# A change to a kernel

A Trainium2 kernel in Tile. Each change is traced through the code before it is run; then its result is given, and at the end why.

## The inputs

From the reference program:

~~~python
D_MODEL = 1024
BATCH = 1
SEQ = 1024
DEPTH = 2
GRID_W = 64
CTX_LEN = 256
W_CONV = D_MODEL
W_LRU = D_MODEL
W_EVEN = W_CONV + W_LRU
N_LRU_HEADS = 8
LRU_HEAD_DIM = W_LRU // N_LRU_HEADS
CONV_WIDTH = 31
CONV_PAD = (15, 15)
SHORT_CONV_WIDTH = 4
SHORT_CONV_PAD = (2, 1)
LRU_C = 8.0
W_POOL = 2 * D_MODEL
POOL_WINDOWS = (2, 4, 8, 16)
N_POOL_GROUPS = len(POOL_WINDOWS)
POOL_GROUP_DIM = W_POOL // N_POOL_GROUPS
N_EVEN = (DEPTH + 1) // 2
N_ODD = DEPTH // 2
RMS_EPS = 1e-6
LN_EPS = 1e-5
kernel_name = "hybrid_conv_rglru_pool_prefix_dit"
_drawn_inputs = setup_inputs
def setup_inputs(seed: int = 0) -> dict:
    key = jax.random.key(seed)
    ks = jax.random.split(key, 32)
    f32 = jnp.float32
    def nrm(k, shape, s):
        return s * jax.random.normal(k, shape, f32)
    ua = jax.random.uniform(ks[20], (N_EVEN, 2, W_LRU), f32, 0.9, 0.999)
    pa = ua ** (1.0 / LRU_C)
    lam = jnp.log(pa) - jnp.log1p(-pa)
    return {
        "x": nrm(ks[0], (BATCH, SEQ, D_MODEL), 1.0),
        "c": nrm(ks[1], (BATCH, D_MODEL), 1.0),
        "ctx": nrm(ks[2], (BATCH, CTX_LEN, D_MODEL), 1.0),
        "c_ctx": nrm(ks[3], (D_MODEL,), 1.0),
        "norm_g": 1.0 + nrm(ks[4], (DEPTH, D_MODEL), 0.1),
        "mod_w": nrm(ks[5], (DEPTH, D_MODEL, 3 * D_MODEL), 0.5 * D_MODEL ** -0.5),
        "mod_b": nrm(ks[6], (DEPTH, 3 * D_MODEL), 0.02),
        "ev_w_in": nrm(ks[7], (N_EVEN, D_MODEL, 3 * W_CONV + 2 * W_LRU), D_MODEL ** -0.5),
        "ev_conv_w": nrm(ks[8], (N_EVEN, CONV_WIDTH, W_CONV), CONV_WIDTH ** -0.5),
        "ev_conv_b": nrm(ks[9], (N_EVEN, W_CONV), 0.02),
        "ev_ln_g": 1.0 + nrm(ks[10], (N_EVEN, W_CONV), 0.1),
        "ev_ln_b": nrm(ks[11], (N_EVEN, W_CONV), 0.02),
        "ev_sconv_w": nrm(ks[12], (N_EVEN, SHORT_CONV_WIDTH, W_LRU), SHORT_CONV_WIDTH ** -0.5),
        "ev_sconv_b": nrm(ks[13], (N_EVEN, W_LRU), 0.02),
        "ev_w_r": nrm(ks[14], (N_EVEN, 2, N_LRU_HEADS, LRU_HEAD_DIM, LRU_HEAD_DIM), LRU_HEAD_DIM ** -0.5),
        "ev_b_r": nrm(ks[15], (N_EVEN, 2, W_LRU), 0.02),
        "ev_w_i": nrm(ks[16], (N_EVEN, 2, N_LRU_HEADS, LRU_HEAD_DIM, LRU_HEAD_DIM), LRU_HEAD_DIM ** -0.5),
        "ev_b_i": nrm(ks[17], (N_EVEN, 2, W_LRU), 0.02),
        "ev_lam": lam,
        "ev_w_out": nrm(ks[18], (N_EVEN, W_EVEN, D_MODEL), W_EVEN ** -0.5),
        "od_w_in": nrm(ks[21], (N_ODD, D_MODEL, 2 * W_POOL), D_MODEL ** -0.5),
        "od_w_grp": nrm(ks[22], (N_ODD, N_POOL_GROUPS, POOL_GROUP_DIM, POOL_GROUP_DIM), POOL_GROUP_DIM ** -0.5),
        "od_scale": 1.0 + nrm(ks[23], (N_ODD, W_POOL), 0.1),
        "od_w_out": nrm(ks[24], (N_ODD, W_POOL, D_MODEL), W_POOL ** -0.5),
        "final_g": 1.0 + nrm(ks[25], (D_MODEL,), 0.1),
    }
def setup_inputs(seed=0):
    import zlib
    import numpy as np
    out = dict(_drawn_inputs(seed))
    spreads = {}
    factors = {'ctx': 9.584,
     'ev_conv_b': 8.0,
     'ev_ln_g': 6.256,
     'ev_ln_b': 32.485,
     'ev_b_r': 51.438,
     'ev_b_i': 25.016,
     'od_scale': 3.492}
    for name, (base, spread) in spreads.items():
        noise = np.random.default_rng([zlib.crc32(name.encode()), seed]).standard_normal(out[name].shape)
        drawn = base * np.exp(spread * noise) if base else spread * noise
        out[name] = __import__('jax').numpy.asarray(drawn.astype(out[name].dtype))
    for name, factor in factors.items():
        out[name] = (out[name] * factor).astype(out[name].dtype)
    return out
~~~

## The kernel

This version passes the check below. Parts that the changes do not touch are left out, as marked.

~~~python
from contextlib import ExitStack
import numpy as np
import concourse.bass as bass
import concourse.tile as tile
from concourse import mybir
from concourse._compat import with_exitstack
F32 = mybir.dt.float32
F32R = mybir.dt.float32r
AF = mybir.ActivationFunctionType
ALU = mybir.AluOpType
PSUM = bass.MemoryType.PSUM
P = 128
S = 1024
C = 256
E = C + S
D = 1024
KT = D // P
H = 512
HALF = (slice(0, H), slice(H, S))
ROW = 64
WINDOWS = (2, 4, 8, 16)
PADW = 8
PW = ROW + 2 * PADW
NR = H // ROW
O_CONVW = 0
O_CONVB = O_CONVW + KT * 31
O_LNG = O_CONVB + KT
O_L4 = O_LNG + KT
O_SCW = O_L4 + KT
O_SCB = O_SCW + KT * 4
O_BR = O_SCB + KT
O_BI = O_BR + 2 * KT
O_LAM = O_BI + 2 * KT
O_NG = O_LAM + 2 * KT
O_MB = O_NG + 2 * KT
O_OS = O_MB + 2 * 3 * KT
O_FG = O_OS + 2 * KT
N_SM = O_FG + KT
BOPS = ("b11", "t2", "b21", "t1", "t3", "t4", "b22")
@with_exitstack
def body(ctx, tc, xT, ctxT, cc, modT, win, gw, wout, wu, grp, wg, wo1, small, edge, ident, outT):
    nc = tc.nc
    mult, add, sub = ALU.mult, ALU.add, ALU.subtract
    base = ctx.enter_context(tc.tile_pool(name="base", bufs=1))
    dpool = ctx.enter_context(tc.tile_pool(name="dpool", bufs=16))
    xpool = ctx.enter_context(tc.tile_pool(name="xpool", bufs=KT))
    wpool = ctx.enter_context(tc.tile_pool(name="wpool", bufs=2))
    tpool = ctx.enter_context(tc.tile_pool(name="tpool", bufs=4))
    apool = ctx.enter_context(tc.tile_pool(name="apool", bufs=2))
    pm = ctx.enter_context(tc.tile_pool(name="pm", bufs=4, space=PSUM))
    pc = ctx.enter_context(tc.tile_pool(name="pc", bufs=2, space=PSUM))
    dram = ctx.enter_context(tc.tile_pool(name="dram", bufs=1, space=bass.MemoryType.DRAM))
    wfold = [dram.tile([4, P, KT, P], F32, tag=f"wfold{g}", name=f"wfold{g}") for g in range(4)]
    yb_raw = [dram.tile([P, S], F32, tag=f"yb_raw{j}", name=f"yb_raw{j}") for j in range(KT)]
    y_raw = [{n: dram.tile([P, 2 * S], F32, tag=f"y_{n}_{p}", name=f"y_{n}_{p}") for n in BOPS} for p in range(2)]
    x1_part = [dram.tile([P, S], F32, tag=f"x1_part{j}", name=f"x1_part{j}") for j in range(KT)]
    def dtile(name, dt=F32):
        return dpool.tile([P, S], dt, tag="d", name=name)
    def xtile(name, dt=F32):
        return xpool.tile([P, S], dt, tag="x", name=name)
    def ttile(name):
        return tpool.tile([P, H], F32, tag="t", name=name)
    def atile(name):
        return apool.tile([P, NR * PW], F32, tag="acc", name=name)
    def psum(name):
        return pm.tile([P, H], F32, tag="mm", name=name)
    def split(src, hi, lo, eng):
        return (nc.scalar.copy(hi, src),
                eng.tensor_tensor(out=lo, in0=src, in1=hi.bitcast(F32), op=sub))
    def wload(src, name, eng, n=D, out=None):
        raw = wpool.tile([P, n], F32, tag="wr", name=f"wr_{name}")
        nc.sync.dma_start(raw, src)
        if out is None:
            hi = wpool.tile([P, n], F32R, tag="wh", name=f"wh_{name}")
            lo = wpool.tile([P, n], F32R, tag="wl", name=f"wl_{name}")
        else:
            hi, lo = out(f"wh_{name}", F32R), out(f"wl_{name}", F32R)
        split(raw, hi, lo, eng)
        return hi, lo
    def mm3(ps, w, xs, cols, ks=KT):
        hi, lo = w
        xh, xl = xs
        for k in range(ks):
            kc = slice(k * P, (k + 1) * P)
            nc.tensor.matmul(ps, hi[:, kc], xh[k][:, cols], start=(k == 0), stop=False)
            nc.tensor.matmul(ps, hi[:, kc], xl[k][:, cols], start=False, stop=False)
            nc.tensor.matmul(ps, lo[:, kc], xh[k][:, cols], start=False, stop=(k == ks - 1))
    sm = base.tile([P, N_SM], F32, name="sm")
    nc.sync.dma_start(sm, small)
    eg = base.tile([P, 4 * 16], F32, name="eg")
    nc.sync.dma_start(eg, edge)
    def col(o, n=1):
        return sm[:, o : o + n]
    ones = base.tile([P, P], F32, name="ones")
    nc.vector.memset(ones, 1.0 / D)
    eps_r = base.tile([P, 1], F32, name="eps_r")
    nc.vector.memset(eps_r, 1e-6)
    eps_l = base.tile([P, 1], F32, name="eps_l")
    nc.vector.memset(eps_l, 1e-5)
    tiny = base.tile([P, 1], F32, name="tiny")
    nc.vector.memset(tiny, 1e-34)
    NL = 2 * KT
    lam = col(O_LAM, NL)
    chalf = base.tile([P, NL], F32, name="chalf")
    cneg = base.tile([P, NL], F32, name="cneg")
    sa = base.tile([P, NL], F32, name="sa")
    sb = base.tile([P, NL], F32, name="sb")
    sz = base.tile([P, NL], F32, name="sz")
    nc.scalar.activation(sa, lam, AF.Abs)
    nc.scalar.activation(sa, sa, AF.Exp, scale=-1.0)
    nc.vector.tensor_scalar(out=sb, in0=sa, scalar1=2.0, scalar2=None, op0=add)
    nc.vector.reciprocal(sb, sb)
    nc.vector.tensor_tensor(out=sz, in0=sa, in1=sb, op=mult)
    nc.vector.tensor_tensor(out=sb, in0=sz, in1=sz, op=mult)
    nc.vector.memset(sa, 1.0 / 17.0)
    for n in range(7, -1, -1):
        nc.vector.tensor_tensor(out=sa, in0=sa, in1=sb, op=mult)
        nc.vector.tensor_scalar(out=sa, in0=sa, scalar1=1.0 / (2 * n + 1), scalar2=None, op0=add)
    nc.vector.tensor_tensor(out=sa, in0=sa, in1=sz, op=mult)
    nc.vector.tensor_scalar(out=sb, in0=lam, scalar1=-1.0, scalar2=0.0, op0=mult, op1=ALU.max)
    nc.vector.scalar_tensor_tensor(out=sa, in0=sa, scalar=2.0, in1=sb, op0=mult, op1=add)
    nc.vector.tensor_scalar(out=chalf, in0=sa, scalar1=4.0, scalar2=None, op0=mult)
    nc.vector.tensor_scalar(out=cneg, in0=sa, scalar1=-8.0, scalar2=None, op0=mult)
    def rstd(acc, eps, name):
        n = acc.shape[-1]
        ps = pc.tile([P, S], F32, tag="cv", name=f"ms_{name}")
        nc.tensor.matmul(ps[:, :n], ones, acc, start=True, stop=True)
        rt = ttile(f"sq_{name}")
        nc.scalar.activation(rt[:, :n], ps[:, :n], AF.Sqrt, bias=eps)
        nc.vector.reciprocal(acc, rt[:, :n])
    m0 = base.tile([P, 2, 3 * KT], F32, name="m0")
    a0 = base.tile([P, 2, KT], F32, name="a0")
    m1 = base.tile([P, 1, 3 * KT], F32, name="m1")
    a1 = base.tile([P, 1, KT], F32, name="a1")
    def mod_tile(t, l, m, raw, vecs, junk):
        for i, vec in enumerate(vecs):
            nc.vector.scalar_tensor_tensor(out=junk, in0=raw, scalar=1.0, in1=vec,
                                           op0=mult, op1=mult, accum_out=t[:, i, m : m + 1])
        n = len(vecs)
        v = t[:, :n, m]
        nc.vector.tensor_tensor(out=v, in0=v, in1=col(O_MB + l * 3 * KT + m).to_broadcast([P, n]), op=add)
    def mod_scale(t, a, l, k):
        n = t.shape[1]
        nc.vector.scalar_tensor_tensor(out=a[:, :, k], in0=t[:, :, KT + k], scalar=1.0,
                                       in1=col(O_NG + l * KT + k).to_broadcast([P, n]), op0=add, op1=mult)
    def load_c(i, t, part=slice(0, D)):
        nc.sync.dma_start(t, cc[i, part].partition_broadcast(P))
        nc.scalar.activation(t, t, AF.Silu)
    def fold(g, raw_tile, out_tile, g_tile=None, w_tile=None):
        g_tile = g_tile or dtile
        gh, gl = [], []
        for i in range(2):
            raw = raw_tile(f"graw_{g}_{i}")
            nc.sync.dma_start(raw, grp[g, i])
            th = g_tile(f"gh_{g}_{i}", F32R)
            tl = g_tile(f"gl_{g}_{i}", F32R)
            split(raw, th, tl, nc.vector)
            gh += [th[:, 0:H], th[:, H:D]]
            gl += [tl[:, 0:H], tl[:, H:D]]
        yield
        if w_tile is not None:
            ws = [wload(wu[g, kp], f"wu_{g}_{kp}", nc.gpsimd, out=w_tile[kp]) for kp in range(KT // 2)]
            yield
        for kp in range(KT // 2):
            wh, wl = wload(wu[g, kp], f"wu_{g}_{kp}", nc.gpsimd) if w_tile is None else ws[kp]
            o = None
            for s in range(2):
                ps = psum(f"fold_{g}_{kp}_{s}")
                for i in range(4):
                    kc = slice(i * 2 * P + s * P, i * 2 * P + (s + 1) * P)
                    nc.tensor.matmul(ps, wh[:, kc], gh[i], start=(i == 0), stop=False)
                    nc.tensor.matmul(ps, wh[:, kc], gl[i], start=False, stop=False)
                    nc.tensor.matmul(ps, wl[:, kc], gh[i], start=False, stop=(i == 3))
                dst = wfold[g][:, :, 2 * kp : 2 * kp + 2, :]
                if out_tile is None:
                    o = vtile(f"fo_{g}_{kp}_{s}")
                    nc.scalar.copy(o, ps)
                    nc.scalar.dma_start(dst[:, :, s, :].rearrange("m p c -> p m c"),
                                      o.rearrange("p (m c) -> p m c", c=P))
                    continue
                if s == 0:
                    o = out_tile(f"fo_{g}_{kp}")
                nc.scalar.copy(o.rearrange("p (m s c) -> p s m c", s=2, c=P)[:, s],
                               ps.rearrange("p (m c) -> p m c", c=P))
            if out_tile is not None:
                nc.sync.dma_start(dst.rearrange("m p s c -> p m (s c)"),
                                  o.rearrange("p (m c) -> p m c", c=2 * P))
            yield
    cpool = tc.alloc_tile_pool(name="cpool", bufs=1)
    cL = cpool.tile([P, D], F32, name="cL")
    hh, hl, ch, cl = [], [], [], []
    with ExitStack() as sctx:
        fpool = sctx.enter_context(tc.tile_pool(name="fpool", bufs=3))
        mpool = sctx.enter_context(tc.tile_pool(name="mpool", bufs=4))
        spool = sctx.enter_context(tc.tile_pool(name="spool", bufs=1))
        def rawm(name):
            return mpool.tile([P, D], F32, tag="m", name=name)
        def fo_tile(name):
            return fpool.tile([P, D], F32, tag="fo", name=name)
        folds = (u for g in range(2) for u in fold(g, rawm, fo_tile))
        def fold_some(n):
            for _ in range(n):
                next(folds, None)
        cC = spool.tile([P, D], F32, name="cC")
        cx = [spool.tile([P, D], F32, name=f"cx_{i}") for i in range(2)]
        xs = []
        acc = [atile("ssq0"), atile("ssq1")]
        accc = spool.tile([P, C], F32, name="ssqc")
        def sumsq(acc_, v, n, first, name):
            if first:
                nc.scalar.activation(acc_[:, :n], v, AF.Square)
            else:
                q = ttile(name)
                nc.scalar.activation(q[:, :n], v, AF.Square)
                nc.gpsimd.tensor_tensor(out=acc_[:, :n], in0=acc_[:, :n], in1=q[:, :n], op=add)
        junk = spool.tile([P, D], F32, name="junk")
        def modulation(k):
            for m in (k, KT + k):
                raw = rawm(f"mod0_{m}")
                nc.sync.dma_start(raw, modT[0, m])
                mod_tile(m0, 0, m, raw, (cL, cC), junk)
            mod_scale(m0, a0, 0, k)
        cth = [cpool.tile([P, D], F32R, name=f"cth{i}") for i in range(2)]
        ctl = [cpool.tile([P, D], F32R, name=f"ctl{i}") for i in range(2)]
        def modulate(k):
            t = xs[k]
            for h in range(2):
                nc.vector.tensor_tensor(out=t[:, HALF[h]], in0=t[:, HALF[h]], in1=acc[h][:, :H], op=mult)
            nc.scalar.activation(t, t, AF.Identity, bias=m0[:, 0, k : k + 1], scale=a0[:, 0, k : k + 1])
            th, tl = dtile(f"h0h_{k}", F32R), dtile(f"h0l_{k}", F32R)
            split(t, th, tl, nc.vector)
            hh.append(th)
            hl.append(tl)
            i, q4 = k // 4, k % 4
            cs = slice(q4 * C, (q4 + 1) * C)
            nc.gpsimd.tensor_scalar(out=cx[i][:, cs], in0=cx[i][:, cs], scalar1=a0[:, 1, k : k + 1],
                                    scalar2=m0[:, 1, k : k + 1], op0=mult, op1=add)
            ch.append(cth[i][:, cs])
            cl.append(ctl[i][:, cs])
            if q4 == 3:
                split(cx[i], cth[i], ctl[i], nc.gpsimd)
        fold_some(2)
        load_c(0, cL)
        load_c(1, cC)
        for k in range(KT):
            t = xtile(f"x_{k}")
            nc.sync.dma_start(t, xT[k])
            xs.append(t)
            for h in range(2):
                sumsq(acc[h], t[:, HALF[h]], H, k == 0, f"xsq_{k}_{h}")
            if k % 2:
                modulation(k // 2)
                fold_some(1)
        for h in range(2):
            rstd(acc[h][:, :H], eps_r, f"x{h}")
        for i in range(2):
            nc.sync.dma_start(cx[i].rearrange("p (k n) -> p k n", n=C),
                              ctxT[4 * i : 4 * i + 4].rearrange("k p n -> p k n"))
            for q4 in range(4):
                sumsq(accc, cx[i][:, q4 * C : (q4 + 1) * C], C, i + q4 == 0, f"csq_{i}_{q4}")
        rstd(accc, eps_r, "c")
        for i in range(2):
            v = cx[i].rearrange("p (k n) -> p k n", n=C)
            nc.vector.tensor_tensor(out=v, in0=v, in1=accc.unsqueeze(1).to_broadcast([P, 4, C]), op=mult)
        for k in range(KT):
            if k < KT // 2:
                modulation(KT // 2 + k)
            modulate(k)
            fold_some(1)
    with ExitStack() as actx:
        upool = actx.enter_context(tc.tile_pool(name="upool", bufs=4, reuse_waits="tile"))
        lpool = actx.enter_context(tc.tile_pool(name="lpool", bufs=6, reuse_waits="tile"))
        def utile(name, dt=F32):
            return upool.tile([P, E], dt, tag="u", name=name)
        def ltile(name, dt=F32):
            return lpool.tile([P, E], dt, tag="l", name=name)
        def recurrence(j, uc, gates):
            rs, ius, ats = gates[0::2], gates[1::2], []
            for d in range(2):
                cd = d * KT + j
                at = ltile(f"a{j}_{d}")
                ats.append(at)
                nc.scalar.activation(at, rs[d], AF.Exp, scale=cneg[:, cd : cd + 1])
                th = nc.scalar.activation(rs[d], rs[d], AF.Tanh, scale=chalf[:, cd : cd + 1])
                nc.gpsimd.tensor_tensor(out=ius[d], in0=ius[d], in1=uc, op=mult)
            for d in range(2):
                r, iu, at = rs[d], ius[d], ats[d]
                with tc.issue_after(th.ins):
                    nc.scalar.activation(r, r, AF.Sqrt, bias=tiny)
                nc.gpsimd.tensor_tensor(out=iu, in0=iu, in1=r, op=mult)
                nc.vector.scalar_tensor_tensor(out=iu, in0=at, scalar=1.0, in1=iu, op0=add, op1=mult)
# ... lines 292 to 302 left out
            nc.gpsimd.tensor_tensor(out=hs[:, C:], in0=hs[:, C:], in1=ius[1][:, C:], op=add)
            nc.sync.dma_start(yb_raw[j], hs[:, C:])
            m = 2 * KT + j
            raw = ltile(f"mod0_{m}")
            nc.sync.dma_start(raw[:, :D], modT[0, m])
            mod_tile(m0, 0, m, raw[:, :D], (cL,), raw[:, :D])
        state = None
        us = []
        def project_xb(j):
            w = wload(win[3 * KT + j], f"xb{j}", nc.gpsimd)
            xb = utile(f"xb{j}")
            for h in range(2):
                ps = psum(f"xb{j}_{h}")
                mm3(ps, w, (hh, hl), HALF[h])
                nc.scalar.copy(xb[:, C + h * H : C + (h + 1) * H], ps)
            ps = psum(f"xbc{j}")
            mm3(ps[:, :C], w, (ch, cl), slice(0, C))
            nc.scalar.copy(xb[:, :C], ps[:, :C])
            return xb
        xb = project_xb(0)
        for j in range(KT):
            uc = utile(f"uc{j}")
            nc.scalar.activation(uc, xb, AF.Identity, bias=col(O_SCB + j), scale=col(O_SCW + 4 * j + 2))
            for a, b in ((0, C), (C, E)):
                for k, o in ((0, -2), (1, -1), (3, 1)):
                    lo_, hi_ = a + max(0, -o), b - max(0, o)
                    nc.vector.scalar_tensor_tensor(out=uc[:, lo_:hi_], in0=xb[:, lo_ + o : hi_ + o],
                                                   scalar=col(O_SCW + 4 * j + k), in1=uc[:, lo_:hi_],
                                                   op0=mult, op1=add)
            uh, ul = utile(f"uh{j}", F32R), utile(f"ul{j}", F32R)
            split(uc, uh, ul, nc.gpsimd)
            w = wload(win[KT + j], f"vg{j}", nc.gpsimd)
            sg = []
            for h in range(2):
                ps = psum(f"vg{j}_{h}")
                mm3(ps, w, (hh, hl), HALF[h])
                t = ttile(f"sg{j}_{h}")
                nc.scalar.activation(t, ps, AF.Sigmoid)
                sg.append(t)
            w = wload(win[j], f"va{j}", nc.gpsimd)
            u = xtile(f"u{j}")
            us.append(u)
            for h in range(2):
                ps = psum(f"va{j}_{h}")
                mm3(ps, w, (hh, hl), HALF[h])
                nc.vector.tensor_tensor(out=u[:, HALF[h]], in0=ps, in1=sg[h], op=mult)
            if j > 0:
                recurrence(j - 1, *state)
            if j + 1 < KT:
                xb = project_xb(j + 1)
            gwh, gwl = wload(gw[j], f"gw{j}", nc.gpsimd, n=4 * P)
            gates = []
            for d in range(2):
# ... lines 356 to 368 left out
    d2pool = ctx.enter_context(tc.tile_pool(name="d2pool", bufs=16, reuse_waits="tile"))
    vpool = ctx.enter_context(tc.tile_pool(name="vpool", bufs=2, reuse_waits="tile"))
    def d2tile(name, dt=F32):
        return d2pool.tile([P, S], dt, tag="d2", name=name)
    hpool = ctx.enter_context(tc.tile_pool(name="hpool", bufs=1))
    m1p = hpool.tile([P, 2 * KT, 2], F32, name="m1p")
    cH = hpool.tile([P, H], F32, name="cH")
    def vtile(name):
        return vpool.tile([P, H], F32, tag="v", name=name)
    KH = KT // 2
    def operand(ops, name, alloc, x):
        hi = [alloc(f"{x}_{name}h{i}", F32R) for i in range(2)]
        lo = [alloc(f"{x}_{name}l{i}", F32R) for i in range(2)]
        halves = lambda ts: [t[:, h] for t in ts for h in HALF]
        ops[name] = halves(hi), halves(lo)
    def split_op(ops, name, i, src):
        hi, lo = ops[name]
        return split(src, hi[i], lo[i], nc.gpsimd if i % 2 else nc.vector)
    def block_sums(b11, b12, b21, b22, t3, eng):
        eng.tensor_tensor(out=t3, in0=b22, in1=b12, op=sub)
        eng.tensor_tensor(out=b12, in0=b12, in1=b11, op=sub)
        eng.tensor_tensor(out=b11, in0=b22, in1=b12, op=sub)
        eng.tensor_tensor(out=b21, in0=b11, in1=b21, op=sub)
        return dict(t2=b11, t1=b12, t3=t3, t4=b21, b22=b22)
    loaded = [None]
    def wquad(src, name, ring):
        raw = []
        for i in range(2):
            r = wpool.tile([P, D], F32, tag="wr", name=f"wr_{name}_{i}")
# ... lines 398 to 401 left out
        def op(v, i, eng):
            t = ring(f"wq_{name}_{i}")
            split(v, t[:, HALF[0]], t[:, HALF[1]], eng)
            return t
# ... lines 406 to 418 left out
    def prod(ps, w, op, first, last):
        xh, xl = op
        for k in range(KH):
            hi, lo = w[:, k * P : (k + 1) * P], w[:, H + k * P : H + (k + 1) * P]
            nc.tensor.matmul(ps, hi, xh[k], start=(first and k == 0), stop=False,
                             skip_group_check=not first)
            nc.tensor.matmul(ps, hi, xl[k], start=False, stop=False, skip_group_check=not first)
            mm = nc.tensor.matmul(ps, lo, xh[k], start=False, stop=(k == KH - 1),
                                  skip_group_check=not first)
        return mm
    EVAC = 1000
    def quad(w, name, ops, put, ahead=None):
        p1, p2, p3, p4, p5, p6, p7 = w
        a = psum(f"qa_{name}")
        prod(a, p1, ops["b11"], True, False)
        s1 = ttile(f"s1_{name}")
        with tc.high_priority(offset=EVAC):
            evac_a = nc.scalar.copy(s1, a)
        b = psum(f"qb_{name}")
        prod(b, p6, ops["t2"], True, False)
        s2 = ttile(f"s2_{name}")
        with tc.high_priority(offset=EVAC):
            evac_v = nc.vector.tensor_tensor(out=s2, in0=b, in1=s1, op=add)
        prod(a, p2, ops["b21"], False, True)
        with tc.high_priority(offset=EVAC):
            put(0, 0, a, None, None)
        c = psum(f"qc_{name}")
        prod(c, p5, ops["t1"], True, False)
        s3 = ttile(f"s3_{name}")
        with tc.high_priority(offset=EVAC):
            nc.scalar.copy(s3, c)
        w = None
        if ahead is not None:
            with tc.issue_after(evac_a.ins), tc.issue_after(evac_v.ins):
                w = ahead()
        prod(b, p7, ops["t3"], False, True)
        with tc.high_priority(offset=EVAC):
            nc.vector.tensor_tensor(out=s1, in0=b, in1=s1, op=add)
        with tc.high_priority(offset=EVAC):
            put(1, 1, s3, s1, add)
        d = psum(f"qd_{name}")
        prod(d, p4, ops["t4"], True, True)
        with tc.high_priority(offset=EVAC):
            put(1, 0, s1, d, sub)
        prod(c, p3, ops["b22"], False, True)
        with tc.high_priority(offset=EVAC):
            put(0, 1, s2, c, add)
        return w
    def wr_tile(name):
        return wpool.tile([P, D], F32, tag="wr", name=name)
# ... lines 469 to 471 left out
        th, tl = d2tile(f"ybh{j}", F32R), d2tile(f"ybl{j}", F32R)
# ... lines 473 to 484 left out
    for j0 in range(0, KT, 2):
        acps = []
        for j in (j0, j0 + 1):
            acp = pc.tile([P, S], F32, tag="cv", name=f"conv{j}")
# ... lines 489 to 509 left out
    for h in range(2):
        ps = pc.tile([P, S], F32, tag="cv", name=f"mu{h}")[:, :H]
# ... lines 512 to 535 left out
    def mod_halves():
        for q in range(2):
            load_c(0, cH, HALF[q])
            for k in range(KT):
                for n in (k, KT + k):
# ... lines 541 to 544 left out
                    if q:
                        nc.vector.scalar_tensor_tensor(out=m1[:, 0, n : n + 1], in0=m1p[:, n, 0:1],
                                                       scalar=m1p[:, n, 1:2], in1=col(O_MB + 3 * KT + n),
                                                       op0=add, op1=add)
                if q:
                    mod_scale(m1, a1, 1, k)
                yield
    mods = mod_halves()
    for j in range(KT):
        u = us[j]
        for h in range(2):
            nc.vector.tensor_tensor(out=u[:, HALF[h]], in0=u[:, HALF[h]], in1=lnacc[h][:, :H], op=mult)
        nc.scalar.activation(u, u, AF.Silu, bias=col(O_L4 + j), scale=col(O_LNG + j))
    ya = {}
    for name in BOPS[:4]:
        operand(ya, name, d2tile, "ya")
    kept = {name: [] for name in BOPS[4:]}
    for i in range(KH):
        for j in (i, KH + i):
            w = wload(win[2 * KT + j], f"ga{j}", nc.gpsimd)
            for h in range(2):
                ps = psum(f"ga{j}_{h}")
                mm3(ps, w, (hh, hl), HALF[h])
                nc.scalar.activation(ps, ps, AF.Silu)
                v = us[j][:, HALF[h]]
                nc.vector.tensor_tensor(out=v, in0=v, in1=ps, op=mult)
# ... lines 571 to 573 left out
        split_op(ya, "b21", i, b21)
        t1, t2, t3, t4 = b11, ttile(f"yat2_{i}"), b12, b21
        nc.vector.tensor_tensor(out=t1, in0=b12, in1=b11, op=sub)
        nc.vector.tensor_tensor(out=t3, in0=b22, in1=b12, op=sub)
        nc.vector.tensor_tensor(out=t2, in0=b22, in1=t1, op=sub)
        nc.vector.tensor_tensor(out=t4, in0=t2, in1=b21, op=sub)
        split_op(ya, "t2", i, t2)
        split_op(ya, "t1", i, t1)
        for name, v in zip(BOPS[4:], (t3, t4, b22)):
            kept[name].append(v)
        for _ in range((6, 6, 4, 0)[i]):
            next(mods)
    ring_n = 0
    def ring_w(name):
        nonlocal ring_n
        tag = ("wh", "wl", "d", "d")[ring_n % 4]
        ring_n += 1
        return dtile(name, F32R) if tag == "d" else wpool.tile([P, D], F32R, tag=tag, name=name)
    def wo_weights(m):
        return wquad([wout[m + i, 0] for i in range(2)], f"woa{m}", ring_w)
    def added(gate, m, i, h, x, y, op, dst=None):
        t = vtile(f"xp{m}_{i}_{h}")
        dst = t if dst is None else dst
        nc.sync.dma_start(t, x1_part[m + i][:, HALF[h]])
        if y is not None:
            eng = nc.gpsimd if (i, h) == (1, 1) else nc.vector
            eng.tensor_tensor(out=x, in0=x, in1=y, op=op)
        nc.vector.scalar_tensor_tensor(out=dst, in0=x, scalar=gate[:, 0, 2 * KT + m + i : 2 * KT + m + i + 1],
                                       in1=t, op0=mult, op1=add)
        nc.sync.dma_start(x1_part[m + i][:, HALF[h]], dst)
    w0 = wo_weights(0)
    for name in BOPS[4:]:
# ... lines 606 to 608 left out
    x1 = [None] * KT
    nacc = [atile("n1acc0"), atile("n1acc1")]
    def square_acc(acc_, v, first, name):
        if first:
            nc.scalar.activation(acc_, v, AF.Square)
        else:
            q = ttile(name)[:, : v.shape[-1]]
            nc.scalar.activation(q, v, AF.Square)
            nc.vector.tensor_tensor(out=acc_, in0=acc_, in1=q, op=add)
    def woa(m, w, ahead):
        def put(i, h, x, y, op):
            if (i, h) == (0, 0):
                for q in range(2):
                    x1[m + q] = xtile(f"x1_{m + q}")
            v = x1[m + i][:, HALF[h]]
            added(m0, m, i, h, x, y, op, v)
            square_acc(nacc[h][:, :H], v, (m, i) == (0, h), f"n1q{m}_{i}_{h}")
        return quad(w, f"woa{m}", ya, put, ahead)
    idD = cH[:, :P]
    nc.sync.dma_start(idD, ident)
    def rstd_cols(acc, name):
        n = acc.shape[-1]
        nt = n // P
        ps = pc.tile([P, S], F32, tag="cv", name=f"ms_{name}")
        r = hpool.tile([P, H // P], F32, tag="rc", name=f"rc_{name}")[:, :nt]
        for c in range(nt):
            nc.tensor.matmul(ps[:, c : c + 1], acc[:, c * P : (c + 1) * P], ones[:, 0:1], start=True, stop=True)
        nc.scalar.activation(r, ps[:, :nt], AF.Sqrt, bias=eps_r)
        nc.vector.reciprocal(r, r)
        t = ttile(f"dg_{name}")[:, :n]
        nc.vector.tensor_tensor(out=t.rearrange("p (c t) -> p c t", t=P),
                                in0=idD.unsqueeze(1).to_broadcast([P, nt, P]),
                                in1=r.unsqueeze(2).to_broadcast([P, nt, P]), op=mult)
        nc.tensor.matmul(ps[:, H : H + n], ones, t, start=True, stop=True)
        return ps[:, H : H + n]
    fold2 = fold(2, wr_tile, None, d2tile, [None, None, dtile, dtile])
    fold3 = fold(3, wr_tile, None, d2tile, [dtile] * 4)
    for m in range(0, KT, 2):
        w0 = woa(m, w0, (lambda: wo_weights(m + 2)) if m < KT - 2 else None)
    dsh = hpool.tile([P, KH], F32, name="dsh")
    nc.vector.tensor_tensor(out=dsh, in0=m1[:, 0, KH:KT], in1=m1[:, 0, 0:KH], op=sub)
    rs = [rstd_cols(nacc[h][:, :H], f"n1{h}") for h in range(2)]
    for f in (fold2, fold2, fold3, fold3):
        next(f)
    for f in (fold2, fold3):
        for _ in f:
            pass
    def ring_x(name):
        return xpool.tile([P, S], F32R, tag="x", name=name)
    first_ring = iter(["wh", "wl", "wh", "wl"])
    def ring_first(name):
        tag = next(first_ring, None)
        return dtile(name, F32R) if tag is None else wpool.tile([P, D], F32R, tag=tag, name=name)
    def v_weights(m, ring):
        return wquad([wfold[(m + i) // 4][(m + i) % 4].rearrange("p k c -> p (k c)") for i in range(2)], f"v{m}", ring)
    bx = {}
    def split_x(name, i, src, shift, eng):
        hi, lo = bx[name]
        if shift is None:
            split(src, hi[i], lo[i], eng)
        else:
            nc.scalar.activation(hi[i], src, AF.Identity, bias=shift)
            nc.vector.scalar_tensor_tensor(out=lo[i], in0=src, scalar=shift, in1=hi[i].bitcast(F32), op0=add, op1=sub)
    def scaled(h, k):
        v = x1[k][:, HALF[h]]
        nc.vector.scalar_tensor_tensor(out=v, in0=v, scalar=a1[:, 0, k : k + 1], in1=rs[h], op0=mult, op1=mult)
        return v
    def shift(k):
        return m1[:, 0, k : k + 1]
    for name in ("b11", "b21"):
# ... lines 679 to 682 left out
    for i in range(KH):
        split_x("b11", i, scaled(0, i), shift(i), None)
    wv0 = v_weights(0, ring_first)
    for i in range(KH):
        b11, b21 = x1[i][:, HALF[0]], scaled(0, KH + i)
        split_x("b21", i, b21, shift(KH + i), None)
        b12, b22 = scaled(1, i), scaled(1, KH + i)
        t = block_sums(b11, b12, b21, b22, ttile(f"xt3_{i}"), nc.vector)
        split_x("t2", i, t["t2"], shift(KH + i), None)
        split_x("t1", i, t["t1"], None, nc.gpsimd)
        split_x("t3", i, t["t3"], dsh[:, i : i + 1], None)
        split_x("t4", i, t["t4"], None, nc.gpsimd)
        split_x("b22", i, b22, shift(KH + i), None)
    fin = [None, None]
    def rows(t):
        return t.rearrange("p (r t) -> p r t", t=ROW)
    def pool(m, h, vp):
# ... lines 700 to 720 left out
        nc.vector.tensor_tensor(out=left, in0=left,
                                in1=eg[:, eo : eo + hw].unsqueeze(1).to_broadcast([P, NR, hw]), op=mult)
        if hw > 1:
            right = cur[:, :, PADW + ROW - hw + 1 : PADW + ROW]
            nc.vector.tensor_tensor(out=right, in0=right,
                                    in1=eg[:, eo + 8 : eo + 8 + hw - 1].unsqueeze(1).to_broadcast([P, NR, hw - 1]),
                                    op=mult)
        inner = cur[:, :, PADW : PADW + ROW]
        token = vp[:, :, PADW : PADW + ROW]
        nc.vector.scalar_tensor_tensor(out=token, in0=inner, scalar=1.0 / win_, in1=token, op0=mult, op1=sub)
    NK = 2 * KT
    ys = [None] * NK
    def y_store(m, name, v):
        part, i = divmod(m // 2, KH)
        nc.sync.dma_start(y_raw[part][name][:, i * H : (i + 1) * H], v)
    def y_blocks(m):
        return [ys[m + q][:, h] for q in range(2) for h in HALF]
    def y_keep(m):
        b11, b12, b21, b22 = y_blocks(m)
        for name, v in (("b11", b11), ("b21", b21), ("b22", b22)):
            y_store(m, name, v)
    def y_sums(m):
        t = block_sums(*y_blocks(m), vtile(f"yt3_{m}"), nc.vector)
        for name in BOPS[1:2] + BOPS[3:6]:
            y_store(m, name, t[name])
    def y_operand(ops, part, name, raw_tile, alloc):
        hi, lo = [], []
        for q in range(2):
            r = raw_tile(f"yr_{part}_{name}_{q}")
            nc.sync.dma_start(r, y_raw[part][name][:, q * S : (q + 1) * S])
            hi.append(alloc(f"y{part}_{name}h{q}", F32R))
            lo.append(alloc(f"y{part}_{name}l{q}", F32R))
            split(r, hi[q], lo[q], nc.vector if q or name == "b22" else nc.gpsimd)
        halves = lambda ts: [t[:, h] for t in ts for h in HALF]
        ops[name] = halves(hi), halves(lo)
    yops = [{}, {}]
    def y_operands(part, raws, names=BOPS, alloc=None):
        for name in names:
            y_operand(yops[part], part, name, next(raws),
                      alloc or (dtile if name in ("b11", "b21", "t4") else d2tile))
    def wo_ring(tags):
        def ring(name):
            tag = next(tags)
            if tag == "d":
                return dtile(name, F32R)
            if tag == "x":
                return xpool.tile([P, S], F32R, tag="x", name=name)
            return wpool.tile([P, D], F32R, tag=tag, name=name)
        return ring
    def wo1_weights(part, m):
        return wquad([wo1[m + i, part] for i in range(2)], f"wo{part}_{m}", wo1_ring)
    wo1_ring = wo_ring(iter(["x", "x", "x", "wh", "wl", "wh", "wl"] + ["wh", "wl", "d", "d"] * 14))
    vps = []
    for m in range(0, NK, 2):
        wv = wv0 if m == 0 else v_weights(m, ring_x)
        if m == 0:
            for i in range(4):
                vp = wpool.tile([P, D], F32, tag=("wh", "wl")[i % 2], name=f"vp{i}")[:, : NR * PW]
# ... lines 779 to 782 left out
        def to_tokens(i, h, x, y, op):
            if y is None:
                nc.scalar.copy(token[i][h], rows(x))
            else:
                eng = nc.gpsimd if (i, h) == (1, 1) else nc.vector
                eng.tensor_tensor(out=token[i][h], in0=rows(x), in1=rows(y), op=op)
        def to_gate(i, h, x, y, op):
            v = ys[m + i][:, HALF[h]]
            if y is None:
                nc.scalar.activation(v, x, AF.Silu)
            else:
                eng = nc.gpsimd if (i, h) == (1, 1) else nc.vector
                eng.tensor_tensor(out=v, in0=x, in1=y, op=op)
                nc.scalar.activation(v, v, AF.Silu)
# ... lines 797 to 817 left out
        def first_weights():
            w = wo1_weights(0, 0)
            y_operands(0, iter([xtile] * 7), BOPS[4:])
            return w
# ... lines 822 to 828 left out
    GAINED = (1, 2, 3)
    def square_fin(m, h, cols, v):
        first = fin[h] is None
        if first:
            fin[h] = atile(f"fin{h}")
        square_acc(fin[h][:, cols], v, first, f"fq{m}_{h}_{cols.start}")
        if m in GAINED:
            nc.scalar.activation(v, v, AF.Identity, scale=col(O_FG + m))
    for m in range(0, KT, 2):
        def put(i, h, x, y, op):
            added(m1, m, i, h, x, y, op)
            if (m, i, h) == (0, 0, 1):
                y_sums(NK - 2)
        def nxt():
            if m < KT - 2:
                return wo1_weights(0, m + 2)
            w = wo1_weights(1, 0)
            y_operands(1, iter([xtile] * 2), BOPS[5:])
            return w
# ... lines 848 to 854 left out
    def gated(k, v, x):
        return nc.vector.scalar_tensor_tensor(out=v, in0=x, scalar=m1[:, 0, 2 * KT + k : 2 * KT + k + 1],
                                              in1=v, op0=mult, op1=add)
    def x2_load(m):
        with tc.issue_after(loaded[0].ins):
            for k in (m, m + 1):
                x1[k] = (xtile if k < KH else dtile)(f"x2_{k}")
                nc.sync.dma_start(x1[k], x1_part[k])
    x2_load(0)
    for m in range(0, KT - 4, 2):
        def put(i, h, x, y, op):
            v = x1[m + i][:, HALF[h]]
            if y is not None:
                eng = nc.gpsimd if (i, h) == (1, 1) else nc.vector
                eng.tensor_tensor(out=x, in0=x, in1=y, op=op)
            gated(m + i, v, x)
            square_fin(m + i, h, slice(0, H), v)
        def ahead():
            w = wo1_weights(1, m + 2)
            x2_load(m + 2)
            return w
        w = quad(w, f"wo1_{m}", yops[1], put, ahead)
    ops = yops[1]
    def prod_cols(ps, wp, op, first, last, cols):
        xh, xl = op
        return prod(ps[:, cols], wp, ([v[:, cols] for v in xh], [v[:, cols] for v in xl]), first, last)
    after = [None]
    def ordered(f, *args, **kw):
        with ExitStack() as octx:
            if after[0] is not None:
                octx.enter_context(tc.issue_after(after[0].ins))
            after[0] = f(*args, **kw)
    def square(k, cols):
        q = ttile(f"fq{k}_{cols.start}")[:, : cols.stop - cols.start]
        nc.scalar.activation(q, x1[k][:, cols], AF.Square)
        return q
    def fin_add(cols, q):
        h = cols.start // H
        acc_ = fin[h][:, cols.start - h * H : cols.stop - h * H]
        return nc.vector.tensor_tensor(out=acc_, in0=acc_, in1=q, op=add)
    def fin_cols(cols, ps):
        n, h = cols.stop - cols.start, cols.start // H
        off, nt = cols.start - h * H, n // P
        sums = ps[:, :nt]
        for c in range(nt):
            nc.tensor.matmul(sums[:, c : c + 1], fin[h][:, off + c * P : off + (c + 1) * P], ones[:, 0:1],
                             start=True, stop=True)
        r = hpool.tile([P, nt], F32, tag=f"rc_{cols.start}", name=f"rc_{cols.start}")
        nc.scalar.activation(r, sums, AF.Sqrt, bias=eps_r)
        return ps[:, -n:], r
    def fin_root(cols, root, r):
        n = root.shape[-1]
        ordered(nc.vector.reciprocal, r, r)
        t = ttile(f"dg_{cols.start}")[:, :n]
        ordered(nc.vector.tensor_tensor, out=t.rearrange("p (c t) -> p c t", t=P),
                in0=idD.unsqueeze(1).to_broadcast([P, n // P, P]),
                in1=r.unsqueeze(2).to_broadcast([P, n // P, P]), op=mult)
        nc.tensor.matmul(root, ones, t, start=True, stop=True)
        rr = dtile(f"rr_{cols.start}")[:, :n]
        nc.scalar.copy(rr, root)
        return root, rr
# ... lines 916 to 963 left out
    wb, _, _ = last_half0(m, wa, ahead)
    _, mm, after[0] = last_half0(m + 2, wb)
    nc.scalar.activation(dsh[:, 0:1], fin[0][:, 0:1], AF.Sqrt)
    fps = [pc.tile([P, S], F32, tag="cv", name=f"fin_ms{h}") for h in range(2)]
    first, second = slice(H, H + H // 2), slice(H + H // 2, S)
    whole, local = slice(0, H), [slice(0, H // 2), slice(H // 2, H)]
    def product(w, op, c, part, start):
        nonlocal mm
        with tc.issue_after(mm.ins):
            mm = prod_cols(c, w, ops[op], start, not start, part)
    def p5(m, w, c, part, cols):
        product(w[4], "t1", c, part, True)
        s3 = ttile(f"s3_l{m}_{cols.start}")[:, : cols.stop - cols.start]
        nc.scalar.copy(s3, c[:, part])
        ordered(gated, m + 1, x1[m + 1][:, cols], s3)
        return square(m + 1, cols)
    def p3(m, w, c, part, cols):
        product(w[2], "b22", c, part, False)
        ordered(gated, m, x1[m][:, cols], c[:, part])
        return square(m, cols)
    c4, c6 = psum("qc_l"), [psum(f"qc_l{n}") for n in range(2)]
    q5 = p5(m, wa, c4, whole, HALF[1])
    sums0 = fin_cols(HALF[0], fps[0])
# ... lines 987 to 1002 left out
    ordered(fin_add, second, q6[1])
    sums2 = fin_cols(second, psum("fin_ms2"))
    root1 = fin_root(first, *sums1)
    for _ in out0:
# ... lines 1007 to 1009 left out
        for _ in fin_out(cols, *root):
            pass
def layout(i):
    f = lambda a: np.ascontiguousarray(np.asarray(a))
    def cols(w):
        k, m = w.shape
        return w.reshape(k // P, P, m // P, P).transpose(2, 1, 0, 3).reshape(m // P, P, k)
    def vec(v):
        v = np.asarray(v)
        return v.reshape(-1, P).T
    x = np.asarray(i["x"])[0]
    cx = np.asarray(i["ctx"])[0]
    mw = np.asarray(i["mod_w"])
    w_in = np.asarray(i["ev_w_in"])[0]
    w_out = np.asarray(i["ev_w_out"])[0]
    od_in = np.asarray(i["od_w_in"])[0]
    od_grp = np.asarray(i["od_w_grp"])[0]
    od_out = np.asarray(i["od_w_out"])[0]
    w_r, w_i = np.asarray(i["ev_w_r"])[0], np.asarray(i["ev_w_i"])[0]
    conv_w = np.asarray(i["ev_conv_w"])[0]
    sconv_w = np.asarray(i["ev_sconv_w"])[0]
    gates = np.stack([w_r[0], w_r[1], w_i[0], w_i[1]])
    gates = gates.transpose(1, 2, 0, 3).reshape(KT, P, 4 * P)
    wu = od_in[:, : 2 * D]
    wu = wu.reshape(4, 2 * P, 4, 4, P).transpose(2, 0, 4, 3, 1)
    wu = wu.reshape(4, 4, P, 4 * 2 * P)
    grp = od_grp.reshape(4, 2, 2, P, H).transpose(0, 1, 3, 2, 4).reshape(4, 2, P, 2 * H)
    wout = np.stack([cols(w_out[:D]), cols(w_out[D:])], axis=1)
    od_out = od_out.reshape(2, KT // 2, 2, P, D).transpose(0, 2, 1, 3, 4).reshape(2, D, D)
    wo1 = np.stack([cols(od_out[0]), cols(od_out[1])], axis=1)
    small = np.concatenate([
        conv_w.reshape(31, KT, P).transpose(2, 1, 0).reshape(P, KT * 31),
        vec(i["ev_conv_b"]), vec(i["ev_ln_g"]), vec(i["ev_ln_b"]),
        sconv_w.reshape(4, KT, P).transpose(2, 1, 0).reshape(P, KT * 4),
        vec(i["ev_sconv_b"]), vec(i["ev_b_r"]), vec(i["ev_b_i"]), vec(i["ev_lam"]),
        vec(i["norm_g"]), vec(i["mod_b"]), vec(i["od_scale"]), vec(i["final_g"]),
    ], axis=1)
    edge = np.ones((4, 16), np.float32)
    for g, w in enumerate(WINDOWS):
        for t in range(w // 2):
            edge[g, t] = w / (t + w // 2)
        for q in range(w // 2 - 1):
            t = ROW - w // 2 + 1 + q
            edge[g, 8 + q] = w / (ROW - t + w // 2)
    edge = np.tile(edge.reshape(1, 64), (P, 1))
    return {
        "xT": f(x.T.reshape(KT, P, S)),
        "ctxT": f(cx.T.reshape(KT, P, C)),
        "cc": f(np.stack([np.asarray(i["c"])[0], np.asarray(i["c_ctx"])])),
        "modT": f(mw.transpose(0, 2, 1).reshape(2, 3 * KT, P, D)),
        "win": f(cols(w_in)),
        "gw": f(gates),
        "wout": f(wout),
        "wu": f(wu),
        "grp": f(grp),
        "wg": f(cols(od_in[:, 2 * D :])),
        "wo1": f(wo1),
        "small": f(small),
        "edge": f(edge),
        "ident": np.eye(P, dtype=np.float32) * np.float32(D),
    }
def kernel(**inputs):
    import concourse.bacc as bacc
    from concourse.bass_utils import run_bass_kernel_spmd
    nc = bacc.Bacc("TRN2", target_bir_lowering=False, num_devices=1)
    arrays, args = layout(inputs), []
    for name, a in arrays.items():
        args.append(nc.dram_tensor(name, a.shape, mybir.dt.from_np(a.dtype), kind="ExternalInput").ap())
    args.append(nc.dram_tensor("outT", (KT, P, S), F32, kind="ExternalOutput").ap())
    with tile.TileContext(nc, schedule_with_timeline_sim=True) as tc:
        body(tc, *args)
    r = run_bass_kernel_spmd(nc, [arrays], core_ids=[0])
    out = np.asarray(r.results[0]["outT"])
    return np.ascontiguousarray(out.reshape(D, S).T).reshape(1, S, D)
~~~

## The check

Each version is built for the chip and then run in the instruction-level simulator with its race detector on. The run must end, and the outputs must be finite and agree with the reference within bounds. A version can fail by a data race, a semaphore race, a deadlock, NaN or inf, wrong values, a read of memory that it has not written, or a refusal by the build. The simulator fills memory that was never written with NaN and refuses most reads of bytes that still belong to an earlier tile. Tile gives a tile its slot at its first write; tiles of one tag take their slots in the order in which the code first writes them, while other ready work may be reordered; a deadlock over slots is found when the kernel is built.

## Change 1, to the kernel above

~~~diff
--- before.py
+++ after.py
@@ -38,7 +38,7 @@
 N_SM = O_FG + KT
 BOPS = ("b11", "t2", "b21", "t1", "t3", "t4", "b22")
 @with_exitstack
-def body(ctx, tc, xT, ctxT, cc, modT, win, gw, wout, wu, grp, wg, wo1, small, edge, ident, outT):
+def body(ctx, tc, xT, ctxT, cc, ccol, modT, modW, win, gw, wout, wu, grp, wg, wo1, small, edge, ident, outT):
     nc = tc.nc
     mult, add, sub = ALU.mult, ALU.add, ALU.subtract
     base = ctx.enter_context(tc.tile_pool(name="base", bufs=1))
@@ -123,11 +123,26 @@
     nc.vector.tensor_scalar(out=cneg, in0=sa, scalar1=-8.0, scalar2=None, op0=mult)
     def rstd(acc, eps, name):
         n = acc.shape[-1]
-        ps = pc.tile([P, S], F32, tag="cv", name=f"ms_{name}")
+        ps = psum(f"ms_{name}")
         nc.tensor.matmul(ps[:, :n], ones, acc, start=True, stop=True)
         rt = ttile(f"sq_{name}")
         nc.scalar.activation(rt[:, :n], ps[:, :n], AF.Sqrt, bias=eps)
         nc.vector.reciprocal(acc, rt[:, :n])
+    def rstd_cols(acc, name, idD, rpool):
+        n = acc.shape[-1]
+        nt = n // P
+        ps = pc.tile([P, S], F32, tag="cv", name=f"ms_{name}")
+        r = rpool.tile([P, H // P], F32, tag="rc", name=f"rc_{name}")[:, :nt]
+        for c in range(nt):
+            nc.tensor.matmul(ps[:, c : c + 1], acc[:, c * P : (c + 1) * P], ones[:, 0:1], start=True, stop=True)
+        nc.scalar.activation(r, ps[:, :nt], AF.Sqrt, bias=eps_r)
+        nc.vector.reciprocal(r, r)
+        t = ttile(f"dg_{name}")[:, :n]
+        nc.vector.tensor_tensor(out=t.rearrange("p (c t) -> p c t", t=P),
+                                in0=idD.unsqueeze(1).to_broadcast([P, nt, P]),
+                                in1=r.unsqueeze(2).to_broadcast([P, nt, P]), op=mult)
+        nc.tensor.matmul(ps[:, H : H + n], ones, t, start=True, stop=True)
+        return ps[:, H : H + n]
     m0 = base.tile([P, 2, 3 * KT], F32, name="m0")
     a0 = base.tile([P, 2, KT], F32, name="a0")
     m1 = base.tile([P, 1, 3 * KT], F32, name="m1")
@@ -222,15 +237,40 @@
             mod_scale(m0, a0, 0, k)
         cth = [cpool.tile([P, D], F32R, name=f"cth{i}") for i in range(2)]
         ctl = [cpool.tile([P, D], F32R, name=f"ctl{i}") for i in range(2)]
+        idx = spool.tile([P, P], F32, name="idx")
+        ccv = spool.tile([P, KT, 2], F32, name="ccv")
+        def mod_rows():
+            pst = psum("modt")
+            for j in range(2):
+                ps = psum(f"modr_{j}")
+                for q in range(KT // 2):
+                    raw = rawm(f"modw_{j}_{q}")
+                    nc.sync.dma_start(raw, modW[j, q])
+                    for k in range(2):
+                        nc.tensor.matmul(ps[:2], ccv[:, 2 * q + k], raw[:, HALF[k]],
+                                         start=(q + k == 0), stop=(q == KT // 2 - 1 and k == 1))
+                row = ttile(f"modrow_{j}")[:2]
+                nc.scalar.copy(row, ps[:2])
+                for e in range(KT // 2):
+                    m = j * KT + KT // 2 + e
+                    v = pst[:, 2 * m : 2 * m + 2]
+                    nc.tensor.matmul(v, row[:, e * P : (e + 1) * P], idx[:2, :2], start=True, stop=True)
+                    nc.vector.scalar_tensor_tensor(out=m0[:, :, m], in0=v, scalar=1.0 / D,
+                                                   in1=col(O_MB + m).to_broadcast([P, 2]), op0=mult, op1=add)
+            for k in range(KT // 2, KT):
+                mod_scale(m0, a0, 0, k)
         def modulate(k):
             t = xs[k]
+            shift = m0[:, 0, k : k + 1]
             for h in range(2):
-                nc.vector.tensor_tensor(out=t[:, HALF[h]], in0=t[:, HALF[h]], in1=acc[h][:, :H], op=mult)
-            nc.scalar.activation(t, t, AF.Identity, bias=m0[:, 0, k : k + 1], scale=a0[:, 0, k : k + 1])
+                nc.vector.scalar_tensor_tensor(out=t[:, HALF[h]], in0=t[:, HALF[h]], scalar=a0[:, 0, k : k + 1],
+                                               in1=rx[h], op0=mult, op1=mult)
             th, tl = dtile(f"h0h_{k}", F32R), dtile(f"h0l_{k}", F32R)
-            split(t, th, tl, nc.vector)
+            nc.scalar.activation(th, t, AF.Identity, bias=shift)
+            nc.vector.scalar_tensor_tensor(out=tl, in0=t, scalar=shift, in1=th.bitcast(F32), op0=add, op1=sub)
             hh.append(th)
             hl.append(tl)
+        def modulate_ctx(k):
             i, q4 = k // 4, k % 4
             cs = slice(q4 * C, (q4 + 1) * C)
             nc.gpsimd.tensor_scalar(out=cx[i][:, cs], in0=cx[i][:, cs], scalar1=a0[:, 1, k : k + 1],
@@ -242,17 +282,24 @@
         fold_some(2)
         load_c(0, cL)
         load_c(1, cC)
+        nc.sync.dma_start(ccv, ccol)
+        nc.scalar.activation(ccv, ccv, AF.Silu)
+        nc.sync.dma_start(idx, ident)
         for k in range(KT):
             t = xtile(f"x_{k}")
             nc.sync.dma_start(t, xT[k])
             xs.append(t)
             for h in range(2):
                 sumsq(acc[h], t[:, HALF[h]], H, k == 0, f"xsq_{k}_{h}")
+            if k % 4 == 1:
+                fold_some(1)
             if k % 2:
                 modulation(k // 2)
-                fold_some(1)
-        for h in range(2):
-            rstd(acc[h][:, :H], eps_r, f"x{h}")
+        rx = [rstd_cols(acc[h][:, :H], f"x{h}", idx, spool) for h in range(2)]
+        mod_rows()
+        fold_some(1)
+        for k in range(KT // 2):
+            modulate(k)
         for i in range(2):
             nc.sync.dma_start(cx[i].rearrange("p (k n) -> p k n", n=C),
                               ctxT[4 * i : 4 * i + 4].rearrange("k p n -> p k n"))
@@ -262,11 +309,14 @@
         for i in range(2):
             v = cx[i].rearrange("p (k n) -> p k n", n=C)
             nc.vector.tensor_tensor(out=v, in0=v, in1=accc.unsqueeze(1).to_broadcast([P, 4, C]), op=mult)
-        for k in range(KT):
-            if k < KT // 2:
-                modulation(KT // 2 + k)
+        fold_some(1)
+        for k in range(KT // 2):
+            modulate_ctx(k)
+        for k in range(KT // 2, KT):
             modulate(k)
+            modulate_ctx(k)
             fold_some(1)
+        fold_some(20)
     with ExitStack() as actx:
         upool = actx.enter_context(tc.tile_pool(name="upool", bufs=4, reuse_waits="tile"))
         lpool = actx.enter_context(tc.tile_pool(name="lpool", bufs=6, reuse_waits="tile"))
@@ -626,28 +676,13 @@
         return quad(w, f"woa{m}", ya, put, ahead)
     idD = cH[:, :P]
     nc.sync.dma_start(idD, ident)
-    def rstd_cols(acc, name):
-        n = acc.shape[-1]
-        nt = n // P
-        ps = pc.tile([P, S], F32, tag="cv", name=f"ms_{name}")
-        r = hpool.tile([P, H // P], F32, tag="rc", name=f"rc_{name}")[:, :nt]
-        for c in range(nt):
-            nc.tensor.matmul(ps[:, c : c + 1], acc[:, c * P : (c + 1) * P], ones[:, 0:1], start=True, stop=True)
-        nc.scalar.activation(r, ps[:, :nt], AF.Sqrt, bias=eps_r)
-        nc.vector.reciprocal(r, r)
-        t = ttile(f"dg_{name}")[:, :n]
-        nc.vector.tensor_tensor(out=t.rearrange("p (c t) -> p c t", t=P),
-                                in0=idD.unsqueeze(1).to_broadcast([P, nt, P]),
-                                in1=r.unsqueeze(2).to_broadcast([P, nt, P]), op=mult)
-        nc.tensor.matmul(ps[:, H : H + n], ones, t, start=True, stop=True)
-        return ps[:, H : H + n]
     fold2 = fold(2, wr_tile, None, d2tile, [None, None, dtile, dtile])
     fold3 = fold(3, wr_tile, None, d2tile, [dtile] * 4)
     for m in range(0, KT, 2):
         w0 = woa(m, w0, (lambda: wo_weights(m + 2)) if m < KT - 2 else None)
     dsh = hpool.tile([P, KH], F32, name="dsh")
     nc.vector.tensor_tensor(out=dsh, in0=m1[:, 0, KH:KT], in1=m1[:, 0, 0:KH], op=sub)
-    rs = [rstd_cols(nacc[h][:, :H], f"n1{h}") for h in range(2)]
+    rs = [rstd_cols(nacc[h][:, :H], f"n1{h}", idD, hpool) for h in range(2)]
     for f in (fold2, fold2, fold3, fold3):
         next(f)
     for f in (fold2, fold3):
@@ -1056,7 +1091,9 @@
         "xT": f(x.T.reshape(KT, P, S)),
         "ctxT": f(cx.T.reshape(KT, P, C)),
         "cc": f(np.stack([np.asarray(i["c"])[0], np.asarray(i["c_ctx"])])),
+        "ccol": f(np.stack([np.asarray(i["c"])[0], np.asarray(i["c_ctx"])]).reshape(2, KT, P).transpose(2, 1, 0)),
         "modT": f(mw.transpose(0, 2, 1).reshape(2, 3 * KT, P, D)),
+        "modW": f(mw[0].reshape(KT // 2, 2, P, 3, 2, H)[:, :, :, :2, 1].transpose(3, 0, 2, 1, 4).reshape(2, KT // 2, P, D)),
         "win": f(cols(w_in)),
         "gw": f(gates),
         "wout": f(wout),
~~~

### Trace

1. The hunks in order.
   - The signature gains `ccol` and `modW`.
   - `rstd` moves from tag `cv` (pool `pc`) to `mm` (pool `pm`).
   - `rstd_cols` moves up and takes `idD` and `rpool`. It uses tags `cv`, `rc`, `t`.
   - New `spool` tiles `idx` [128,128] and `ccv` [128,8,2]. `mod_rows` uses tags `mm`, `m`, `t` and writes `m0`, `a0`.
   - `modulate` is refolded around `rx`. `modulate_ctx` is split from it.
   - New loads of `ccv` and `idx`, and a new interleave of `fold_some`, `rstd_cols`, `mod_rows` and `modulate`.
   - The late `rstd_cols` definition goes; its call passes `idD, hpool`.
   - `layout` gains two arrays.

2. Argument order. The dict order is now xT, ctxT, cc, ccol, modT, modW, win, and so on. `body` reads xT, ctxT, cc, ccol, modT, modW, win. They agree, with `outT` still last.

3. `ccol`: `reshape(2, KT, P).transpose(2, 1, 0)` gives [p,k,i] = c_i[128k+p]. `ccv[:, 2*q+k]` is therefore a [128,2] stationary operand holding features 128(2q+k)+p for both vectors, after Silu in place. The DMA writes it before the Silu and before any matmul.

4. `modW`: rows split as d = 256q+128k+p, columns as 1024·part+512·half+n. Index `[:, :, :, :2, 1]` keeps parts 0 and 1 and the upper half, with axes (q,k,p,part,n). Transpose (3,0,2,1,4) gives (part,q,p,k,n). Thus `raw[:, HALF[k]]` holds the same features d as `ccv[:, 2q+k]`.
   For j=0 the columns are 512..1023, chunks m=4..7. For j=1 they are 1536..2047, m=12..15. The code sets m = 8j+4+e, which gives the same chunks.

5. Accumulation. The first matmul (q=k=0) has start and (q=3,k=1) has stop, so eight matmuls sum into `ps[:2]`, 512 fp32, one bank. The two `modr_j` tiles are separate PSUM tiles, so neither shares a bank with `pst`.
   The row copy fills two partitions and 512 columns. Then `row[:, e*P:...]` (K=2, M=128) times `idx[:2,:2]` gives [128,2] scaled by D=1024, because `ident` is `eye * D`. The scalar `1.0 / D` removes that exactly, and the bias column is `O_MB + m`, as `mod_tile` uses for l=0.

6. Does interleaving `pst` writes and reads collide? For e=0 PE writes columns 8:10 and DVE reads them. For e=1 PE writes 10:12 with start=True in that same bank; j=1, e=3 ends at 30:32. The Trainium skill's PSUM page says `first_mm` clears bits, not data, and that two engines in one bank and quadrant collide. Tile orders a same-bank pair on one tensor, so PE's second write waits for the DVE read. Each column pair is a one-matmul group, so clearing bits loses no partial sum. Only written columns are read.

7. Coverage of `m0` and `a0`. `modulation(k//2)` at k=1,3,5,7 does k=0..3, chunks 0..3 and 8..11. `mod_rows` does 4..7 and 12..15, then `mod_scale` for 4..7. Every `modulate(k)` read follows its writer in the code.

8. `rstd_cols` at the start. Four one-column matmuls write `ps[:, 0:4]` in bank 0 of the two-bank tile. The root and reciprocal give r per token. `t` is diag(r)·1024 in four blocks. `ones` (1/1024) transposed times `t` broadcasts r into `ps[:, 512:1024]`, bank 1. `rc` has one slot; the second call waits for the first call's last read of r, which depends on nothing from the second. The `rc` tiles sit in `spool`, still open.
   Are the two `rx` tiles overwritten while live? `pc` has two slots and both stay held through `modulate(7)`. The context `rstd` in between would have needed a third, but it now calls `psum`. The next printed `cv` users are the convolutions, later. That closes it.

9. `modulate`: t = (x·a0)·rx, one PSUM tensor input (`rx[h]`) and an SBUF `in0`, as allowed. `th` = t+shift in F32R; `tl` = (t+shift) − th. Together they equal x·rstd·a0+m0, the former result. `hh` fills 0..7 in order. `ch` fills 0..3, then 4..7, and `split` of `cx[i]` fires at q4=3 after all four quarters of it are scaled.

10. Fold units and the 16 slots of tag `d`. Each fold has five units: the splits, then four `kp`. Ten units in all. Calls: 2 at the start, k=1 and 5, one after `mod_rows` (units 0..4, fold 0 done). `modulate(0..3)` takes 8 tiles. The call after the context norm runs unit 5, taking 4 more: 4+8+4 = 16. `modulate(4)` and `(5)` take the four slots of fold 0, already finished.
   `modulate(6)` then finds 12 h0 tiles and four fold 1 tiles. Those four are released only after unit 9, while units 6 and 7 are the ones written before it; unit 8 follows `modulate(6)` and unit 9 follows `modulate(7)`. Is this a slot cycle?

11. Following units 8 and 9: they first-write tags `wr`, `wh`, `wl`, `mm`, `fo`. Between them and `modulate(6)` stand only `d` tiles and `modulate_ctx`, which allocates no `d` tile. Their inputs are `wu` and fold 1's own `gh`/`gl`, written earlier. Nothing in them waits for h0h_6, so they are ready work that may be scheduled ahead of the blocked write. Their end frees four slots, exactly what `modulate(6)` and `(7)` need. It costs a stall, with no cycle among the printed dependencies. `fold_some(20)` finds an exhausted generator; `next(folds, None)` returns None.

12. Other tags. `m` (four slots): the eight `modw` tiles are each freed after two matmuls. `t`: short-lived rows and diagonals. `mm`: first writes run `modr_0`, `modt`, `modr_1`; at most three are live here, out of four slots.

13. Space. Base about 3360, plus 65536+32768+24576+8192+5120+20480 = 160032 bytes. The start block adds 12288+16384+17408 = 46080, so 206112, plus about 608 for `idx`, `ccv`, `rc`: 206720. The later `upool`+`lpool` block adds 51200 to the same 160032, giving 211232, and already fits. The start block stays below it.

14. Left-out lines: 512 to 535 may call `rstd`. The new `psum` tile is [128,512], enough for a half, but the calls are not visible, so nothing is concluded.

15. Forecast: the algebra, layouts and writers agree, and the `rx` PSUM tiles have no printed competitor. The riskiest new access is the `d` allocation of `modulate(6)`, which waits on later-written fold units; it is closed by those units first-writing only other tags. A build-time deadlock remains the main residual risk. A pass is expected.

Verdict before the run: it passes the check (chance of passing: 80 in 100).

### Result

The version passed the check.

## Why change 1 passed

A near version read memory that it had not written, or went out of bounds:

~~~text
RuntimeError: Attempt to read data for sbuf tensor cx_0_178 (id: 23) accessed memory that's uninitialized
~~~

From that version to this one:

~~~diff
--- before.py
+++ after.py
@@ -271,4 +271,5 @@
             hh.append(th)
             hl.append(tl)
+        def modulate_ctx(k):
             i, q4 = k // 4, k % 4
             cs = slice(q4 * C, (q4 + 1) * C)
@@ -310,6 +311,9 @@
             nc.vector.tensor_tensor(out=v, in0=v, in1=accc.unsqueeze(1).to_broadcast([P, 4, C]), op=mult)
         fold_some(1)
+        for k in range(KT // 2):
+            modulate_ctx(k)
         for k in range(KT // 2, KT):
             modulate(k)
+            modulate_ctx(k)
             fold_some(1)
         fold_some(20)
~~~

The change moves `modulate(0)` to `modulate(3)` ahead of the DMA into `cx[i]`, so the two halves of the old `modulate` must part. The token half needs only `xs[k]`, `rx`, `m0` and `a0`, all written by then. The context half scales `cx[i][:, cs]` in place and needs the `ctxT` load and the multiply by `accc` first.

The line that keeps this right is `def modulate_ctx(k):`, with its calls for k = 0..3 placed after the `accc` multiply and those for 4..7 inside the last loop.

The near version lacks that line and both calls, so the context lines stay inside `modulate`. For k = 0..3, `i = k // 4` is 0, and the Pool `tensor_scalar` reads `cx[0]` before the DMA in code order. The message names `cx_0_178` as uninitialized, which matches; it does not name the reading instruction, so that `tensor_scalar` is likely the one.

The deciding rule comes from the code and the message: a read traced before its tile is written finds bytes that are uninitialized or still belong to an earlier tile. In the kernel before the change, the load and the context norm stood ahead of the whole `modulate` loop.

On a chip. No chip run of this version is shown, and a pass in the simulator leaves that open.

The trace in hindsight. The tile counts, chunk ranges, PSUM columns and byte totals recount correctly. Step 9 came nearest the real risk but checked only that `split` fires after four scaled quarters; it never asked whether `cx[0]` is loaded and normalised before `modulate_ctx(0)`. Step 10 carried the main doubt, the four fold 1 slots that `modulate(6)` and `modulate(7)` need before units 8 and 9 are written; the completed build settles that there is no slot deadlock. The pass also settles the `cv` and space doubts of steps 8 and 13 for this build. Step 14 touched left-out lines and concluded nothing from them.

To carry over. When part of a loop is hoisted above a load, list every tile the hoisted body reads or updates in place, and check that each one's DMA and intermediate scaling still come earlier in the code.
